# A change to a kernel

A Trainium2 kernel in raw Bass. Each change is traced through the code before it is run; then its result is given, and at the end why.

## The inputs

From the reference program:

~~~python
D_MODEL = 1024
BATCH = 1
SEQ = 512
DEPTH = 2
N_MIXERS = 2
N_A_LAYERS = (DEPTH + 1) // 2
N_B_LAYERS = DEPTH // 2
GDN_HEADS = 8
GDN_DK = 128
GDN_DV = 128
GDN_CONV = 4
GDN_CHUNK = 64
GDN_HK = GDN_HEADS * GDN_DK
GDN_HV = GDN_HEADS * GDN_DV
GDN_IN = 2 * GDN_HK + 2 * GDN_HV + 2 * GDN_HEADS
GDN_CONV_CH = 2 * GDN_HK + GDN_HV
DSW_GROUPS = ((128, 1), (512, 4), (2048, 16))
DSW_N_GROUPS = len(DSW_GROUPS)
DSW_HEADS = 8
DSW_DH = 64
DSW_HG = DSW_HEADS * DSW_DH
DSW_IN = 3 * DSW_N_GROUPS * DSW_HG
REL_BUCKETS = 32
REL_MAX_DIST = 2048
REL_HEADS = DSW_N_GROUPS * DSW_HEADS
FFN_HIDDEN = -(-8 * D_MODEL // (3 * 256)) * 256
RMS_EPS = 1e-6
HEAD_DIM = 64
ROPE_THETA = 10000.0
NORM_EPS = 1e-6
NEG = -1e30
BRANCH_W = D_MODEL // 2
N_BRANCH = 4
NSA_HEADS = BRANCH_W // HEAD_DIM
NSA_KV = 2
NSA_R = NSA_HEADS // NSA_KV
CMP_LEN = 32
CMP_STRIDE = 16
CMP_HIDDEN = 256
SEL_LEN = 64
SEL_TOPK = 16
NSA_WINDOW = 512
SEL_Q_CHUNK = 32
FORCE_BONUS = 1e3
SWA_KV = 2
Q_BLOCK = 128
def setup_inputs(seed=0):
    out = dict(first_inputs(seed))
    for name, value in second_inputs(seed + 1).items():
        if name != "x":
            out[name + "_2"] = value
    return out
def setup_inputs(seed=0):
    import zlib
    import numpy as np
    out = dict(_drawn_inputs(seed))
    spreads = {}
    factors = {'norm_mix': 2.973,
     'gdn_out_norm': 4.472,
     'dsw_q_norm': 27.738,
     'dsw_k_norm': 21.986,
     'swa_sinks_2': 200.0,
     'conv_b_2': 200.0,
     'conv_ln_b_2': 200.0,
     'ffn_conv_b_2': 69.671,
     'norm_ffn': 6.61,
     'rel_bias': 3.225,
     'norm_mix_pre_2': 4.893,
     'norm_mix_post_2': 28.946,
     'norm_ffn_pre_2': 13.969,
     'norm_ffn_post_2': 28.574,
     'nsa_cmp_pos_2': 60.165,
     'conv_ln_g_2': 64.0,
     'pool_scale_2': 11.294,
     'nsa_cmp_w1_2': 2.726}
    for name, (base, spread) in spreads.items():
        noise = np.random.default_rng([zlib.crc32(name.encode()), seed]).standard_normal(out[name].shape)
        drawn = base * np.exp(spread * noise) if base else spread * noise
        out[name] = jnp.asarray(drawn.astype(out[name].dtype))
    for name, factor in factors.items():
        out[name] = (out[name] * factor).astype(out[name].dtype)
    return out
~~~

## The kernel

This version passes the check below. Parts that the changes do not touch are left out, as marked.

~~~python
import math
from contextlib import ExitStack, contextmanager
import numpy as np
import concourse.bass as bass
from concourse import mybir
from concourse.alu_op_type import AluOpType as ALU
F32 = mybir.dt.float32
ACT = mybir.ActivationFunctionType
LOG_AND_EXP, GELU, SILU = 6, 11, 18
NEG_TOP = -3.0e38
AX = mybir.AxisListType
ds = bass.ds
P = 128
S = 512
D = 1024
KT = D // P
TT = S // P
# ... lines 18 to 20 left out
GH, GDK, GCONV, GC = 8, 128, 4, 128
# ... lines 22 to 24 left out
LEVELS = 7
HC = GC // 2
# ... lines 27 to 44 left out
    scaled = np.log(d / np.float32(exact)) / np.float32(math.log(2048 / exact))
    large = exact + (scaled * np.float32(BUCKETS - exact)).astype(np.int32)
    return np.where(dist < exact, dist, np.minimum(large, BUCKETS - 1))
def constant_tables():
    p = np.arange(P)
    row, col = p[:, None], p[None, :]
# ... lines 51 to 54 left out
    levels = []
    near, far = row % HC, col[:, :HC]
# ... lines 57 to 102 left out
    def __init__(self, engine, sem, base=0):
        self.engine, self.sem, self.base, self.n = engine, sem, base, 0
# ... lines 105 to 108 left out
class Core:
    def __init__(self, nc, ctx, ins, out):
# ... lines 111 to 116 left out
        self.kept = nc.dram_tensor("residual", (P, KT, S), F32, kind="Internal").ap()
        self.first_weights = ctx.enter_context(nc.semaphore("first_window_weights"))
        sb = lambda name, shape: ctx.enter_context(nc.sbuf_tensor(name, shape, F32))
# ... lines 120 to 125 left out
        self.cond = sb("cond", [P, KT])
        self.halves_added = sb("halves_added", [P, 16])
        self.gains = sb("modulated_gains", [P, DEPTH * 2 * KT])
        self.ident = sb("ident", [P, P])
# ... lines 130 to 135 left out
        self.ps = ctx.enter_context(nc.psum_tensor("psum", [P, 8, 512], F32))
# ... lines 137 to 147 left out
        bank, used = self.banks[self.turn], self.banks[1 - self.turn]
# ... lines 149 to 158 left out
def stream_weights(sp, c, steps, loads, loaded, done, first=0, ahead=0):
# ... lines 160 to 164 left out
def multiply_steps(pe, c, steps, dmas, loaded, done, freed, tiles, kt, weights, moving, ready=None, ready_from=0,
                   first=0, landed=0):
# ... lines 167 to 184 left out
def set_up(c, ring, w_ab, resets, scalars):
    nc, ins = c.nc, c.ins
    rows = []
    def vectors(name, ap, half=None):
# ... lines 189 to 203 left out
    loads, at = [], 0
# ... lines 205 to 221 left out
    with c.stage(x_rows=[P, TT, D]) as (block, sems, x_rows):
        (cond_loaded, vecs_loaded, cleared, turned, copied, cond_ready, squared, rooted) = sems[:8]
# ... lines 224 to 226 left out
        row, cond_rows = x_rows[:, 0, 0:512], c.slots[0][0:KT, 2 * D:2 * D + P]
# ... lines 228 to 319 left out
ADA_REST = ADA_TILES - ADA_FIRST
ADA_ROWS = 4
ADA_LATE = ADA_REST - ADA_ROWS
class Modulation:
    WIDE, CENTRE = P // 2, P // 2 - 1
    def __init__(self, c, sems, rows=5, columns=7):
        self.c, self.rows, self.columns = c, rows, columns
        self.spaced, self.multiplied, self.kept, self.turned, self.biased = sems
# ... lines 328 to 368 left out
    def __init__(self, c, sems, diagonal, gain, shift=None, bank=0):
        self.c, self.diagonal, self.gain, self.shift, self.bank = c, diagonal, gain, shift, bank
        self.diagonal_ready, self.spread, self.scaled, self.ready = sems
# ... lines 372 to 395 left out
class RowStats:
    LAST = KT - 2
    def __init__(self, c, sems, square, total, bank):
        self.c, self.square, self.total, self.bank = c, square, total, bank
# ... lines 400 to 441 left out
        self.loaded, self.done, self.freed, self.before = loaded, done, freed, before
        self.first = before.get("first", 0)
# ... lines 444 to 446 left out
    def sync(self, sp, ahead=0):
# ... lines 448 to 498 left out
class SevenProducts:
    BLOCKS = 4
# ... lines 501 to 503 left out
    HALF = S // 2
    KH = FT // 2
    CHUNKS = ((0, 4), (4, 4), (8, 3))
# ... lines 507 to 512 left out
        self.before = 0
# ... lines 514 to 516 left out
    def operand(self, hidden, name, k):
        at = {"b11": 0, "b21": 0, "b22": 1, "t3": 1}
        if name in at:
            far = name in ("b21", "b22")
# ... lines 521 to 526 left out
    def sync(self, sp, load_in, load_out, ahead=False):
# ... lines 528 to 576 left out
        c, nc, at = self.c, self.c.nc, slice(q * self.HALF, (q + 1) * self.HALF)
# ... lines 578 to 622 left out
        def products(s, bank, hidden, k0, kc, begin, end, folds, first=False):
# ... lines 624 to 696 left out
    def sum_hidden(self, dve, i):
        nc = self.c.nc
        near, far = self.hidden[:, ds(i, 1), :], self.hidden[:, ds(i + self.KH, 1), :]
# ... lines 700 to 709 left out
    def combine(self, dve, n, bank, half, full, c1, c2):
# ... lines 711 to 713 left out
        near, far = slice(0, self.HALF), slice(self.HALF, S)
# ... lines 715 to 744 left out
class LayerAhead:
    HALVES = 2 * ADA_FIRST
    def __init__(self, c, ctx, layer, tile, scratch):
        sb = lambda name, shape: ctx.enter_context(c.nc.sbuf_tensor(name, shape, F32))
        self.c, self.layer, self.scratch = c, layer, scratch
        self.tile = tile.rearrange("p (h k) n -> p h k n", h=2)
        self.scaled = sb("tile_rows", [P, ADA_FIRST, S])
# ... lines 752 to 756 left out
        self.half_loaded = (near_loaded, far_loaded)
# ... lines 758 to 788 left out
    def scale_rows(self, dve, q, u, part):
        c, nc = self.c, self.c.nc
        to = self.scaled[:, ds(q, 1), :]
        if part == 0:
            dve.wait_ge(self.half_loaded[u], q * 16 + 16)
        for at in (2 * part, 2 * part + 1):
            k = 4 * u + at
            row, col = self.tile[:, u, at:at + 1, :], c.cond[:, k:k + 1]
# ... lines 797 to 804 left out
    def sum_tiles(self, pe):
        c, nc = self.c, self.c.nc
        pe.wait_ge(self.link, KT * ADA_FIRST)
        for j in range(ADA_FIRST):
            for t in range(4):
                last = nc.tensor.matmul(c.ps[:, 2, 4 * j + t:4 * j + t + 1], self.scaled[:, j, t * P:(t + 1) * P], c.ones[:, 0:1],
                                        start=True, stop=True)
        last.then_inc(self.summed, 1)
    def add_bias(self, dve):
        c, nc, n = self.c, self.c.nc, 4 * ADA_FIRST
        at, b = 4 * ADA_TILES * self.layer, c.column("b_ada") + 4 * ADA_TILES * self.layer
# ... lines 816 to 819 left out
def swiglu(c, layer, ahead=None):
    nc = c.nc
    w_in, w_out = c.ins["w_ffn_in"][layer, :, :], c.ins["w_ffn_out"][layer, :, :]
    with c.nc.sbuf_tensor(f"ffn_hidden{layer}", [P, FT, S], F32) as hidden:
# ... lines 824 to 911 left out
                def tiles(i, q=None, u=None, first=0):
                    for s in range(first, 2):
                        ffn.combine_in(dve, i, s, gate[:, s, :], up[:, s, :])
                        if q is not None:
                            ahead.scale_rows(dve, q, u, s)
                        dve.wait_ge(ffn.combined, i * 8 + (4 * s + 12))
                        dve.wait_ge(gated, i * 2 + (s + 1))
                        nc.vector.tensor_tensor(hidden[:, ds(i + s * ffn.KH, 1), :], up[:, s, :], gate[:, s, :], ALU.mult
                                                ).then_inc(ffn.multiplied, 1)
                    ffn.sum_hidden(dve, i)
# ... lines 922 to 948 left out
def write_out(c):
    nc = c.nc
    with c.stage(x_rows=[P, TT, D]) as (block, sems, x_rows):
        turned, copied, stored = sems[:3]
# ... lines 953 to 971 left out
def gdn_rows(c, layer, decay_rows, decay_cols, ring, w_ab, resets, scalars):
    nc = c.nc
    G, E, B = range(3)
    with c.stage(stacked=[P, S], work=[GH, 4, S], root=[P, S]) as (block, sems, stacked, work, root):
# ... lines 976 to 980 left out
        row = ring[1][:, 0, :]
# ... lines 982 to 1039 left out
        def _(dve):
# ... lines 1041 to 1058 left out
            dve.wait_ge(turned, 1)
# ... lines 1060 to 1070 left out
class HeadProducts(SevenProducts):
# ... lines 1072 to 1084 left out
        nc, b, at = self.c.nc, lambda j: self.block(self.c.slots[pair], j), n * 8 + 4 * pair
# ... lines 1086 to 1100 left out
    def multiply(self, pe, n, pair, which, first=False):
        c, nc, at = self.c, self.c.nc, n * 8 + 4 * pair
# ... lines 1103 to 1129 left out
    def put(self, to, at, x, y):
        self.c.nc.vector.tensor_tensor(to[..., at], x, y, ALU.add).then_inc(self.combined, 1)
    def combine_early(self, dve, n, pair, c1, c2):
        nc, p, at, step = self.c.nc, self.product, n * 8 + 4 * pair, n * 2 + pair
        u2, u3, u4 = (self.work[:, j, :] for j in range(3))
        near = slice(0, self.HALF)
# ... lines 1136 to 1144 left out
    def combine_late(self, dve, n, pair, c1, c2):
        nc, p, at, step = self.c.nc, self.product, n * 8 + 4 * pair, n * 2 + pair
        u2, u3, u4 = (self.work[:, j, :] for j in range(3))
        far = slice(self.HALF, S)
# ... lines 1149 to 1153 left out
def gdn_heads(c, st, decay_rows, decay_cols):
    nc = c.nc
    G, E, B = range(3)
    with c.stage(two_qkv=[P, 2, 3, S], root=[P, 2, S], picks=[GH, 2, P], hot=[GH, GH], chunkmask=[P, P]) as (
# ... lines 1158 to 1234 left out
        def _(act):
# ... lines 1236 to 1246 left out
            def begin(n, s):
                filter_tile(n, s, 0)
                filter_tile(n, s, 1)
                nc.scalar.activation(picks[:, s, :], c.ones[0:GH, :], ACT.Copy, scale=hot[:, ds(n, 1)]).then_inc(picked, 1)
# ... lines 1251 to 1255 left out
            def head(n, s, follow):
# ... lines 1257 to 1270 left out
                nc.scalar.activation(st["qd"][:, ds(n, 1), :], c.ps[:, 6, :].unsqueeze(1), ACT.Exp).then_inc(grown_ready, 1)
                act.wait_ge(grown_ready, n + 1)
                nc.scalar.activation(st["ends"][:, ds(n, 1), :], st["qd"][:, ds(n, 1), GC - 1:S:GC], ACT.Copy).then_inc(ends_ready, 1)
# ... lines 1274 to 1284 left out
        def _(dve):
            cw = c.column("gdn_conv")
            dve.sem_inc(freed, 2)
# ... lines 1288 to 1303 left out
            def head(n, s, follow):
# ... lines 1305 to 1322 left out
                nc.vector.tensor_tensor(st["qd"][:, ds(n, 1), :], st["qd"][:, ds(n, 1), :], qkv[:, 0:1, :], ALU.mult).then_inc(q_decayed, 1)
# ... lines 1324 to 1326 left out
                link.do(nc.vector.tensor_tensor(decay, decay,
                                                chunkmask[:, :].unsqueeze(1).to_broadcast([P, TT, P]), ALU.mult))
# ... lines 1329 to 1331 left out
                for t in range(TT):
                    at = slice(t * P, (t + 1) * P)
                    nc.vector.tensor_scalar(st["kbg"][:, ds(n, 1), at], c.ps[:, 5, at], decay_cols[:, t, ds(n + 2 * GH, 1)], None, ALU.mult)
                    nc.vector.tensor_scalar(st["kd"][:, ds(n, 1), at], c.ps[:, 5, at], decay_cols[:, t, ds(n + 3 * GH, 1)], None, ALU.mult)
                dve.wait_ge(v_turned, n + 1)
                for t in range(TT):
                    at = slice(t * P, (t + 1) * P)
                    nc.vector.tensor_scalar(st["vb"][:, ds(n, 1), at], c.ps[:, 6, at], decay_cols[:, t, ds(n + 1 * GH, 1)], None, ALU.mult)
                if follow:
                    seven.combine_early(dve, n + 1, 1, raw[2], z(n + 1))
                    seven.combine_late(dve, n + 1, 1, raw[2], z(n + 1))
                dve.wait_ge(products, n + 1)
# ... lines 1344 to 1350 stand in the diff
            seven.sum_inputs(dve, None)
            seven.combine_early(dve, 0, 0, raw[0], raw[1])
            seven.combine_late(dve, 0, 0, raw[0], raw[1])
            convolve(0, 0, (0, 1))
# ... lines 1355 to 1361 left out
def gdn_core(c, layer, st, tu, uu):
    nc = c.nc
    HALF = GH // 2
    nw, og = st["lt"], st["qd"]
    with c.stage(levels=[P, LEVELS, HC], masked=[P, 2, S], pairs=[P, 2, S], inner=[P, 2, S], scaled=[P, ADA_LATE, S],
                 stats=[P, 3, GH]) as (block, sems, levels, masked, pairs, inner, scaled, stats):
# ... lines 1368 to 1376 stand in the diff
        stats_of_x = RowStats(c, sems[30:34], pairs, normed[:, 0, :], FFN_BANK)
        state = masked[:, :, :].rearrange("p a (h d) -> p (a h) d", d=P)
        v_new = inner[:, :, :].rearrange("p a (h d) -> p (a h) d", d=P)
# ... lines 1380 to 1385 stand in the diff
        pair_of = [pairs[:, b // 2, (b % 2) * W:(b % 2 + 1) * W] for b in range(4)]
# ... lines 1387 to 1393 stand in the diff
        def _(sp):
            sp.dma_start(levels[:, :, :], c.const("levels").rearrange("p (l n) -> p l n", l=LEVELS)).then_inc(consts, 16)
            sp.dma_start(c.x[:, :, :], c.kept).then_inc(x_back, 16)
            for j in range(ADA_LATE):
                for half in range(2):
                    if j:
                        sp.wait_ge(taken, 2 * (j - 1) + half + 1)
                    sp.dma_start(tile[:, half, :, :], columns(c.ins["w_ada"][0, :, :], (ADA_FIRST + ADA_ROWS + j) * 512, 512)
                                 [:, half * (KT // 2):(half + 1) * (KT // 2), :]).then_inc(half_loaded[half], 16)
            sp.wait_ge(taken, 2 * ADA_LATE)
            sp.wait_ge(x_done, (LAST + 1) * GH)
            sp.wait_ge(next_cleared, 1)
            first_ffn_weights(c, sp, layer)
            out.sync(sp)
        @block.gpsimd
# ... lines 1409 to 1415 stand in the diff
                j = i * GH + h
                if j >= 4:
                    pool.wait_ge(x_done, j - 3)
                nc.gpsimd.tensor_tensor(tiles(mask_of[h % 4]), lower[:, h, :, 0:HC],
                                        levels[:, i + 1:i + 2, :].to_broadcast([P, TT, HC]), ALU.mult).then_inc(mask_ready, 1)
            pool.sem_inc(next_cleared, 1)
            pool.wait_ge(consts, 16)
            for h in range(PAIRS_AHEAD):
                pair(h)
            for h in range(GH):
                mask(0, h)
                if h + PAIRS_AHEAD < GH:
                    pair(h + PAIRS_AHEAD)
            for i in range(1, LAST):
                for h in range(GH):
# ... lines 1431 to 1436 stand in the diff
            keep_busy(c, pe, 0, CORE_BUSY)
            def turn(h):
# ... lines 1439 to 1447 stand in the diff
                if i < LAST:
                    pe.wait_ge(mask_ready, j + 1)
                if i == 0:
                    pe.wait_ge(t_begun, h + 1)
                else:
                    pe.wait_ge(tu_ready, j - GH + 1)
                if j >= 2:
# ... lines 1455 to 1484 stand in the diff
                    at = slice(t * P, (t + 1) * P)
# ... lines 1486 to 1492 stand in the diff
                                                start=True, stop=True)
                last.then_inc(ada_summed, 1)
            turn(0)
            turn(1)
            for i in range(LAST):
# ... lines 1498 to 1500 left out
                    if h >= 1:
                        outer_products(i, h - 1)
                    if i == 0 and h + 2 < GH:
                        turn(h + 2)
# ... lines 1505 to 1512 stand in the diff
                    keys(h - 2)
            def values(n, f):
                at = slice(n * P, (n + 1) * P)
                if n:
                    pe.wait_ge(s_ready, 2 * n - 1 + f)
                else:
                    pe.wait_ge(tu_ready, (LAST + 1) * GH)
                for j in range(HALF):
                    h = f * HALF + j
                    to = c.ps[:, f, j * P:(j + 1) * P]
                    last = nc.tensor.matmul(to, uu[:, h, at], st["vb"][:, h, at], start=True, stop=(n == 0))
                    if n:
                        last = nc.tensor.matmul(to, nw[:, h, at], state[:, h, :], start=False, stop=True)
                last.then_inc(v_done, 1)
            def outputs(n, f):
                at = slice(n * P, (n + 1) * P)
# ... lines 1529 to 1533 left out
                for j in range(HALF):
                    h = f * HALF + j
                    to = c.ps[:, 2 + f, j * P:(j + 1) * P]
                    if n:
                        nc.tensor.matmul(to, st["qd"][:, h, at], state[:, h, :], start=True, stop=False)
                    last = nc.tensor.matmul(to, st["qk"][:, h, at], v_new[:, h, :], start=(n == 0), stop=True)
                last.then_inc(o_done, 1)
            def updates(n, f):
                at = slice(n * P, (n + 1) * P)
                for j in range(HALF):
                    h = f * HALF + j
                    last = nc.tensor.matmul(c.ps[:, 4 + f, j * P:(j + 1) * P], st["kd"][:, h, at], v_new[:, h, :],
                                            start=True, stop=True)
                last.then_inc(s_done, 1)
            def turn_out(n, f):
# ... lines 1549 to 1553 left out
                for j in range(HALF):
                    last = nc.tensor.transpose(c.ps[:, 6 + f, j * P:(j + 1) * P], normed[:, f, j * P:(j + 1) * P], c.ident[:, :])
                last.then_inc(o_turned, 1)
            pe.wait_ge(w_copied, GH)
            for n in range(NCH + 1):
                if n < NCH:
                    values(n, 0)
                if n:
# ... lines 1562 to 1567 stand in the diff
                if n < NCH - 1:
                    updates(n, 0)
                if n < NCH:
                    outputs(n, 1)
# ... lines 1572 to 1582 left out
                    last.then_inc(out.done, 1)
            stats_of_x.tensor(pe)
            keep_busy(c, pe, 2, 2)
        @block.scalar
# ... lines 1587 to 1593 stand in the diff
                if j >= 2:
                    act.wait_ge(yz_done, j - 1)
                nc.scalar.activation(inner_of[h % 2][at, :], c.ps[at, h % 2, 0:W], ACT.Copy).then_inc(x_copied, 1)
            start(0)
            start(1)
            for i in range(LAST):
                for h in range(GH):
                    copy_inner(i, h)
                    if i == 0 and h + 2 < GH:
                        start(h + 2)
# ... lines 1604 to 1609 stand in the diff
            def copy_values(n, f):
                act.wait_ge(v_done, 2 * n + f + 1)
                if n:
                    act.wait_ge(s_done, 2 * n - 1 + f)
                nc.scalar.activation(v_new[:, f * HALF:(f + 1) * HALF, :],
                                     c.ps[:, f, :].rearrange("p (h d) -> p h d", d=P), ACT.Copy).then_inc(v_copied, 1)
# ... lines 1616 to 1620 left out
            def roots(n, f):
# ... lines 1622 to 1624 left out
                hs = slice(f * HALF, (f + 1) * HALF)
# ... lines 1626 to 1631 left out
                    roots(n, f)
            out.scalar(act, stats_of_x)
        @block.vector
        def _(dve):
# ... lines 1636 to 1658 stand in the diff
                if at == 0:
                    dve.wait_ge(half_loaded[half], i * 16 + 16)
                if k == 0:
                    nc.vector.tensor_scalar(to, row, col, None, ALU.mult).then_inc(ada_link, 1)
                else:
                    dve.wait_ge(ada_link, i * KT + k)
                    nc.vector.scalar_tensor_tensor(to, row, col, to, ALU.mult, ALU.add).then_inc(ada_link, 1)
                if at == KT // 2 - 1:
                    dve.wait_ge(ada_link, i * KT + (k + 1))
# ... lines 1668 to 1674 stand in the diff
                    start(h + PAIRS_AHEAD)
                level(i, h)
                j -= ADA_FROM
                if 0 <= j < ADA_SLOTS:
                    for r in range(j * ROWS // ADA_SLOTS, (j + 1) * ROWS // ADA_SLOTS):
# ... lines 1680 to 1682 left out
            nc.vector.tensor_tensor(c.mod[:, at:at + 4 * ADA_LATE], c.ps[:, 3, 0:4 * ADA_LATE], c.vec[:, b + at:b + at + 4 * ADA_LATE], ALU.add
# ... lines 1684 to 1686 left out
            def advance(n, f):
                dve.wait_ge(s_done, 2 * n + f + 1)
                hs = slice(f * HALF, (f + 1) * HALF)
                if n == 0:
                    nc.vector.tensor_copy(state[:, hs, :], c.ps[:, 4 + f, :].rearrange("p (h d) -> p h d", d=P)).then_inc(s_ready, 1)
                    return
                for j in range(HALF):
                    h = f * HALF + j
                    last = nc.vector.scalar_tensor_tensor(state[:, h, :], state[:, h, :], st["ends"][:, h, n:n + 1],
                                                          c.ps[:, 4 + f, j * P:(j + 1) * P], ALU.mult, ALU.add)
                last.then_inc(s_ready, 1)
            def normalise(n, f):
                hs = slice(f * HALF, (f + 1) * HALF)
# ... lines 1700 to 1709 left out
                nc.vector.tensor_tensor(normed[:, f, :].rearrange("p (h d) -> p h d", d=P),
                                        c.ps[:, 2 + f, :].rearrange("p (h d) -> p h d", d=P),
                                        stats[:, 2, hs].unsqueeze(2).to_broadcast([P, HALF, P]), ALU.mult).then_inc(norm_ready, 1)
            def gate(n, f):
                hs, at = slice(f * HALF, (f + 1) * HALF), slice(n * P, (n + 1) * P)
                gain = c.column("gdn_out_norm")
                dve.wait_ge(o_turned, 2 * n + f + 1)
                nc.vector.scalar_tensor_tensor(og[:, hs, at], c.ps[:, 6 + f, :].rearrange("p (h d) -> p h d", d=P),
                                               c.vec[:, gain:gain + 1], st["z"][:, hs, at], ALU.mult, ALU.mult).then_inc(gated, 1)
# ... lines 1719 to 1727 left out
            dve.wait_ge(x_back, 16)
            out.vector(dve, add_gated(c, layer, 2), stats_of_x)
def gated_deltanet(c, layer):
    nc = c.nc
    with ExitStack() as ctx:
        sb = lambda name, shape: ctx.enter_context(nc.sbuf_tensor(name, shape, F32))
        st = {"z": sb("silu_z", [P, GH, S]), "qd": sb("q_decayed", [P, GH, S]), "qk": sb("qk_decayed", [P, GH, S]),
              "lt": sb("l_transposed", [P, GH, S]), "kbg": sb("keys_beta_decay", [P, GH, S]),
# ... lines 1736 to 1755 left out
class WindowProducts(SevenProducts):
# ... lines 1757 to 1768 left out
        at = 4 * max(g - 1, 0)
# ... lines 1770 to 1776 left out
        nc, b, at = self.c.nc, lambda j: self.block(self.c.slots[m % 2], j), 4 * (m - 1)
# ... lines 1778 to 1782 left out
        nc, b, at = self.c.nc, lambda j: self.block(self.c.slots[m % 2], j), 4 * (m - 1)
# ... lines 1784 to 1787 left out
        bank, half = self.PLACE[r]
        return self.c.ps[:, bank, half * self.HALF:(half + 1) * self.HALF]
    def moving(self, m, name, k):
        if name[0] == "t":
            return self.sums_in[:, int(name[1]) - 1, k, :]
        far, half = name in ("b21", "b22"), name == "b22"
        return self.h_of[m // (WH // 2)][:, k + far * (KT // 2), half * self.HALF:(half + 1) * self.HALF]
    def multiply(self, pe, m, which):
        c, nc, at, g = self.c, self.c.nc, 4 * (m - 1), m // (WH // 2)
# ... lines 1797 to 1818 left out
        nc, p, at = self.c.nc, self.product, 4 * (m - 1)
# ... lines 1820 to 1829 left out
        nc, p, at = self.c.nc, self.product, 4 * (m - 1)
# ... lines 1831 to 1845 left out
def window_attention(c, layer, scratch, biases, o_groups, neg_max, sums, tile):
    nc = c.nc
    NP = WH // 2
    NM, NR = WG * NP, WG * NP * TT
    with c.stage(square=[P, 2, S], root=[P, 2, 8], key_root=[P, S], q_two=[P, 2, S], k_two=[P, 2, S], v_rows=[P, 2, TT, P],
# ... lines 1851 to 1861 left out
        half_loaded = (near_loaded, far_loaded)
# ... lines 1863 to 1865 left out
        LAST = NM - 1
# ... lines 1867 to 1893 left out
        def _(sp):
            def load_half(j, half):
                if j:
                    sp.wait_ge(taken, 2 * (j - 1) + half + 1)
                w = columns(c.ins["w_ada"][1, :, :], (ADA_FIRST + j) * 512, 512)
                sp.dma_start(tile[:, half, :, :], w[:, half * (KT // 2):(half + 1) * (KT // 2), :]).then_inc(half_loaded[half], 16)
# ... lines 1900 to 1925 left out
        def _(pe):
# ... lines 1927 to 1984 left out
            def scores(r):
                m = r // TT
                b, first, nk = keys(r)
# ... lines 1988 to 1998 left out
            def attend(r):
                m = r // TT
                b, first, nk = keys(r)
# ... lines 2002 to 2012 left out
            def turn(r):
                b, first, nk = keys(r)
# ... lines 2015 to 2138 left out
        def _(dve):
# ... lines 2140 to 2165 left out
            def scale_part(r):
                j, b = r // TT, r % TT
                half = b // 2
                to = scaled[:, j % 2, :]
# ... lines 2170 to 2173 left out
                for k in range(2 * b, 2 * b + 2):
                    col, row = c.cond[:, k:k + 1], tile[:, half, k % (KT // 2), :]
# ... lines 2176 to 2218 left out
def window_combine(c, o_groups, neg_max, sums, o):
    nc = c.nc
    WO = 8 * P
    with c.stage(order=[P, WO + 8], mine=[P, 2, TT, 2, WH, TT], weights=[P, WG, TT, WH], top=[P, TT, WH], total=[P, TT, WH],
                 wide=[P, 2, WG, TT, 2, 64], part=[P, 3, S]) as (block, sems, order, mine, weights, top, total, wide, part):
        (consts, masked, ordered, dve_link, differed, exped, weighed, widened, spread, scaled, added, pool_added, next_cleared, x_back) = sems[:14]
# ... lines 2225 to 2274 left out
        def _(dve):
# ... lines 2276 to 2303 left out
            for pair in range(4):
                for g in range(WG):
# ... lines 2306 to 2309 left out
                    to = (o[:, pair, :], part[:, 0, :], part[:, 1 + pair % 2, :])[g]
# ... lines 2311 to 2319 left out
def dilated_attention(c, layer, ahead, scratch):
    nc = c.nc
    with ExitStack() as ctx:
        sb = lambda name, shape: ctx.enter_context(nc.sbuf_tensor(name, shape, F32))
# ... lines 2324 to 2332 left out
    at = c.column(name)
# ... lines 2334 to 2359 left out
    sems = c.next_sems()
    for s, tile in enumerate(compressed_weights(c)):
        sp.wait_ge(done, FT + 3 * SevenProducts.PAIRS + 1 + s)
        for half in range(2):
# ... lines 2364 to 2366 left out
class AttendProducts(SevenProducts):
# ... lines 2368 to 2384 left out
        nc, b, at = self.c.nc, lambda j: self.block(self.c.slots[slot], j), 4 * q
# ... lines 2386 to 2390 left out
        nc, b, at = self.c.nc, lambda j: self.block(self.c.slots[slot], j), 4 * q
# ... lines 2392 to 2396 left out
    def moving(self, name, k):
        if name[0] == "t":
            return self.sums_in[:, int(name[1]) - 1, k, :]
        far, half = name in ("b21", "b22"), name == "b22"
        return self.c.h[:, k + far * (KT // 2), half * self.HALF:(half + 1) * self.HALF]
    def multiply(self, pe, q, slot, far_free):
        c, nc, at = self.c, self.c.nc, 4 * q
# ... lines 2404 to 2422 left out
    def combine_pair(self, dve, q, done, count, t):
        nc, p, at = self.c.nc, self.product, 4 * q
        u2, u3, u4 = (self.work[:, j, :] for j in range(3))
        c1, c2, near, far = self.raw[:, t, :], self.raw[:, t + 1, :], slice(0, self.HALF), slice(self.HALF, S)
# ... lines 2427 to 2440 left out
def attend(c, layer, gates, w1, o_nsa, o_swa, sums_in):
# ... lines 2442 to 2452 left out
    RING = 3
# ... lines 2454 to 2464 left out
        at = br * 8 + g * 4
# ... lines 2466 to 2471 left out
    with c.stage(w2=[P, 2, 2, 64], rope=[P, 2, S], band=[P, 2 * P], causal=[P, S],
# ... lines 2473 to 2491 left out
        after = c.next_sems()
# ... lines 2493 to 2499 left out
        def _(sp):
# ... lines 2501 to 2503 left out
            def swap_halves(g, j):
                for i, t in enumerate(ROPED):
# ... lines 2506 to 2515 left out
                    for block_of in range(4):
                        to, at = 32 * block_of, 32 * (block_of ^ 1)
# ... lines 2518 to 2736 left out
        def _(act):
# ... lines 2738 to 2779 left out
            for g in range(GROUPS):
# ... lines 2781 to 2785 left out
                for t in range(NR + 2):
# ... lines 2787 to 2798 left out
                    if t < NR:
# ... lines 2800 to 2802 left out
                        for a in range(2):
                            for i in range(len(tiles)):
                                st = stats[:, :, t % RING, a, i:i + 1]
# ... lines 2806 to 2822 left out
        def _(dve):
# ... lines 2824 to 2844 left out
            for g in range(GROUPS):
# ... lines 2846 to 2866 left out
                for t in range(NR + 1):
# ... lines 2868 to 2871 left out
                    if t < NR:
                        w, tiles = rounds[t]
                        n, br = len(tiles), tiles[0][0]
                        st = stats[:, :, t % RING, :, 0:n]
# ... lines 2876 to 2901 left out
                    if t >= 1:
# ... lines 2903 to 2905 left out
                        st = stats[:, :, u % RING, :, 0:n]
# ... lines 2907 to 2934 left out
class SevenSteps(SevenProducts):
# ... lines 2936 to 2945 left out
    def operand(self, name, k):
        N = KT // 2
        if name in ("b11", "b21", "b22"):
            far = name in ("b21", "b22")
# ... lines 2950 to 2952 left out
    def sum_inputs(self, dve, n):
# ... lines 2954 to 2960 left out
        to, a, b = of[n]
# ... lines 2962 to 3006 left out
def conv_pool_gates(c, layer, o_conv, o_pool, gates, sums_in):
    nc, w_in, w_gate = c.nc, c.ins["w_in_2"], c.ins["w_gate_2"]
    CT = BW // P
    PAD, PPAD = CONVW - 1, POOLW[-1] - 1
    GLU, POOL, SEVEN, STEPS = CT, CT // 2, 20, 22
    FIRST_GATE = GLU + POOL
# ... lines 3013 to 3202 left out
    def __init__(self, c, sems, out, gain, square, total, diagonal, next_norm=True):
# ... lines 3204 to 3441 left out
        nc.scalar.activation(self.z(n), y, ACT.Copy, scale=self.post(n)).then_inc(self.late_kept, 1)
# ... lines 3443 to 3469 left out
    at = (2 * D if n < KT // 2 else 0) + n % 2 * D
# ... lines 3471 to 3478 left out
        kept, taken, squared, crossed, summed, out_near, out_far, next_cleared = sems[6:14]
# ... lines 3480 to 3667 left out
def conv_ffn(c, layer, late_room, sums_in):
    nc = c.nc
    w_up, w_down = c.ins["ffn_w_up_2"], c.ins["ffn_w_down_2"]
    with c.nc.sbuf_tensor(f"conv_ffn_hidden{layer}", [P, FT, S], F32) as hidden:
# ... lines 3672 to 3757 left out
def second_block(c):
    nc = c.nc
    for layer in range(DEPTH):
        with ExitStack() as ctx:
            sb = lambda name, shape: ctx.enter_context(nc.sbuf_tensor(f"{name}{layer}", shape, F32))
# ... lines 3763 to 3766 left out
            sb = lambda name, shape: branches.enter_context(nc.sbuf_tensor(f"{name}{layer}", shape, F32))
# ... lines 3768 to 3799 left out
~~~

## The check

Each version is built for the chip and then run in the instruction-level simulator with its race detector on. The run must end, and the outputs must be finite and agree with the reference within bounds. A version can fail by a data race, a semaphore race, a deadlock, NaN or inf, wrong values, a read of memory that it has not written, or a refusal by the build. The simulator fills memory that was never written with NaN and refuses most reads of bytes that still belong to an earlier tile.

## Change 1, to the kernel above

~~~diff
--- before.py
+++ after.py
@@ -1344,7 +1344,7 @@
                 flat = decay.rearrange("p t n -> p (t n)")
                 nc.vector.tensor_tensor(st["qk"][:, ds(n, 1), :], c.ps[:, 7, :], flat, ALU.mult)
                 made = c.ps[:, 4, :].rearrange("p (t n) -> p t n", t=TT)
-                near, far = (st["lt"][half, ds(n, 1), :].rearrange("p a (t n) -> p (a t) n", t=TT) for half in (slice(0, HC), slice(HC, P)))
+                near, far = (st["lt"][half, ds(n, 1), :].rearrange("p a (t n) -> p (a t) n", t=TT) for half in (slice(HC, P), slice(0, HC)))
                 nc.vector.tensor_tensor(near, made[0:HC, :, :], decay[0:HC, :, :], ALU.mult)
                 nc.vector.tensor_tensor(far[:, :, 0:HC], made[HC:P, :, HC:P], decay[HC:P, :, HC:P], ALU.mult).then_inc(freed, 1)
             dve.wait_ge(c.x_kept, 16)
@@ -1368,9 +1368,9 @@
         normed, tile = scaled[:, 0:2, :], c.slots[1][:, :].rearrange("p (a k n) -> p a k n", a=2, k=KT // 2)
         (mask_ready, pair_ready, started, turned, x_done, x_copied, yz_done, cleared, tu_ready,
          w_done, w_copied, v_done, v_copied, o_done, squared, summed, rooted, inverted, norm_ready, o_turned, gated,
-         s_done, s_ready) = sems[:23]
+         s_done, s_ready, widened) = sems[:24]
         consts, t_begun = sems[28:30]
-        x_back = sems[41]
+        x_back, pool_link = sems[41:43]
         half_loaded, (taken, ada_link, ada_summed, ada_biased, next_cleared) = sems[34:36], sems[36:41]
         out = ProjectOut(c, lambda n: columns(c.ins["gdn_w_out"][0, :, :], n * P, P), GH, lambda k: og[:, k, :],
                          sems[24:26], sems[26], sems[27])
@@ -1380,6 +1380,7 @@
         square = pairs
         LAST = LEVELS - 2
         BLOCKS = (slice(0, HC), slice(HC, P))
+        CROSSED = ((BLOCKS[0], BLOCKS[1]), (BLOCKS[1], BLOCKS[0]))
         W = TT * HC
         CHUNKS = [slice(t * HC, (t + 1) * HC) for t in range(TT)]
         mask_of = [masked[:, b // 2, (b % 2) * W:(b % 2 + 1) * W] for b in range(4)]
@@ -1387,7 +1388,9 @@
         inner_of = [inner[:, b, 0:W] for b in range(2)]
         lower = st["lt"][:, :, :].rearrange("p h (t n) -> p h t n", t=TT)
         full = uu.rearrange("p h (t n) -> p h t n", t=TT)
-        PAIRS_AHEAD, ADA_FROM, ADA_SLOTS = 3, 4, 40
+        at_of = [slice(b * W, (b + 1) * W) for b in range(2)]
+        PAIRS_AHEAD, ADA_FROM, ADA_SLOTS = 3, 1, 36
+        POOL_ROW = ADA_LATE - 1
         def tiles(ap):
             return ap.rearrange("p (t n) -> p t n", t=TT)
         @block.sync
@@ -1409,7 +1412,7 @@
         def _(pool):
             def pair(h):
                 if h >= 4:
-                    pool.wait_ge(started, h - 3)
+                    pool.wait_ge(turned, h - 3)
                 nc.gpsimd.tensor_tensor(tiles(pair_of[h % 4]), lower[:, h, :, 0:HC],
                                         levels[:, 0:1, :].to_broadcast([P, TT, HC]), ALU.mult).then_inc(pair_ready, 1)
             def mask(i, h):
@@ -1431,6 +1434,20 @@
                     mask(i, h)
                 if i == 1:
                     nc.gpsimd.memset(full[:, :, :, 0:HC], 0.0).then_inc(cleared, 1)
+            to = scaled[:, POOL_ROW, :]
+            for k in range(KT):
+                half, at = k // (KT // 2), k % (KT // 2)
+                row, col = tile[:, half, at, :], c.cond[:, k:k + 1]
+                if at == 0:
+                    pool.wait_ge(half_loaded[half], ADA_LATE * 16)
+                nc.gpsimd.tensor_scalar(row if k else to, row, col, None, ALU.mult).then_inc(pool_link, 1)
+                if k:
+                    pool.wait_ge(pool_link, 2 * k)
+                    nc.gpsimd.tensor_tensor(to, to, row, ALU.add).then_inc(pool_link, 1)
+                if at == KT // 2 - 1:
+                    pool.wait_ge(pool_link, 2 * k + 1)
+                    pool.wait_ge(taken, 2 * POOL_ROW + half)
+                    pool.sem_inc(taken, 1)
         @block.tensor
         def _(pe):
             pe.sem_inc(out.done, 2)
@@ -1439,9 +1456,13 @@
                 pe.wait_ge(started, h + 1)
                 if h >= 2:
                     pe.wait_ge(t_begun, h - 1)
+                first, place = pair_of[h % 4], at_of[h % 2]
                 for at in CHUNKS:
                     for b in BLOCKS:
-                        last = nc.tensor.matmul(c.ps[b, 6 + h % 2, at], tu[b, h, 1, at], c.ident[b, b], start=True, stop=True)
+                        nc.tensor.matmul(c.ps[b, 6, place.start + at.start:place.start + at.stop], first[b, at], c.ident[b, b], start=True, stop=True)
+                    for b, other in CROSSED:
+                        last = nc.tensor.matmul(c.ps[other, 7, place.start + at.start:place.start + at.stop], c.ident[b, b], first[b, at],
+                                                start=True, stop=True)
                 last.then_inc(turned, 1)
             def inner_product(i, h):
                 j = i * GH + h
@@ -1455,30 +1476,32 @@
                     pe.wait_ge(x_copied, j - 1)
                 for t, at in enumerate(CHUNKS):
                     if i < LAST:
-                        for b in BLOCKS:
-                            last = nc.tensor.matmul(c.ps[b, h % 2, at], mask_of[h % 4][b, at], tu[b, h, 0, at], start=True, stop=True)
+                        for b, other in CROSSED:
+                            last = nc.tensor.matmul(c.ps[b, h % 2, at], mask_of[h % 4][other, at], tu[other, h, 0, at], start=True, stop=True)
                     else:
-                        last = nc.tensor.matmul(c.ps[HC:P, h % 2, at], lower[0:HC, h, t, HC:P], tu[0:HC, h, 0, at], start=True, stop=True)
+                        last = nc.tensor.matmul(c.ps[HC:P, h % 2, at], lower[HC:P, h, t, HC:P], tu[HC:P, h, 0, at], start=True, stop=True)
                 last.then_inc(x_done, 1)
             def outer_products(i, h):
-                j, bank = i * GH + h, 2 + h % 4
+                j, bank, place = i * GH + h, 2 + h % 4 // 2 * 2, at_of[h % 2]
                 pe.wait_ge(x_copied, j + 1)
                 if j >= 4:
                     pe.wait_ge(tu_ready, j - 3)
                 x = inner_of[h % 2]
                 if i < LAST:
                     for at in CHUNKS:
-                        for b in BLOCKS[0:1] if i == LAST - 1 else BLOCKS:
-                            nc.tensor.matmul(c.ps[b, bank, at], tu[b, h, 1, at], x[b, at], start=True, stop=True)
-                    for t, at in enumerate(CHUNKS):
+                        to = slice(place.start + at.start, place.start + at.stop)
+                        for b, other in CROSSED:
+                            nc.tensor.matmul(c.ps[other, bank, to], tu[b, h, 1, at], x[b, at], start=True, stop=True)
                         for b in BLOCKS:
-                            last = nc.tensor.matmul(c.ps[b, bank, W + t * HC:W + (t + 1) * HC], x[b, at], tu[b, h, 1, at], start=True, stop=True)
+                            last = nc.tensor.matmul(c.ps[b, bank + 1, to], x[b, at], tu[b, h, 1, at], start=True, stop=True)
                 else:
-                    for t, at in enumerate(CHUNKS):
-                        last = nc.tensor.matmul(c.ps[0:HC, bank, at], x[HC:P, at], full[HC:P, h, t, HC:P], start=True, stop=True)
+                    for at in CHUNKS:
+                        to = slice(place.start + at.start, place.start + at.stop)
+                        last = nc.tensor.matmul(c.ps[0:HC, bank, to], x[HC:P, at], tu[HC:P, h, 1, at], start=True, stop=True)
                 last.then_inc(yz_done, 1)
             def keys(h):
                 pe.wait_ge(tu_ready, LAST * GH + (h + 1))
+                pe.wait_ge(widened, h + 1)
                 if h >= 2:
                     pe.wait_ge(w_copied, h - 1)
                 for t in range(1, TT):
@@ -1486,7 +1509,8 @@
                     last = nc.tensor.matmul(c.ps[:, 6 + h % 2, at], st["kbg"][:, h, at], uu[:, h, at], start=True, stop=True)
                 last.then_inc(w_done, 1)
             def sum_tiles():
-                pe.wait_ge(ada_link, KT * ADA_LATE)
+                pe.wait_ge(ada_link, KT * POOL_ROW)
+                pe.wait_ge(pool_link, 2 * KT - 1)
                 for j in range(ADA_LATE):
                     for t in range(4):
                         last = nc.tensor.matmul(c.ps[:, 3, 4 * j + t:4 * j + t + 1], scaled[:, j, t * P:(t + 1) * P], c.ones[:, 0:1],
@@ -1505,8 +1529,6 @@
             for h in range(GH + 2):
                 if h < GH:
                     inner_product(LAST, h)
-                if h == GH:
-                    sum_tiles()
                 if 1 <= h <= GH:
                     outer_products(LAST, h - 1)
                 if h >= 2:
@@ -1562,6 +1584,8 @@
                     turn_out(n - 1, 0)
                 if n < NCH:
                     values(n, 1)
+                    if n == 0:
+                        sum_tiles()
                     outputs(n, 0)
                 if n:
                     turn_out(n - 1, 1)
@@ -1587,7 +1611,7 @@
         def _(act):
             def start(h):
                 act.wait_ge(turned, h + 1)
-                nc.scalar.activation(tu[:, h, 0, :], c.ps[:, 6 + h % 2, 0:W], ACT.Copy).then_inc(t_begun, 1)
+                nc.scalar.activation(tu[:, h, :, :], c.ps[:, 6:8, at_of[h % 2]], ACT.Copy).then_inc(t_begun, 1)
             def copy_inner(i, h):
                 j, at = i * GH + h, slice(0, P) if i < LAST else BLOCKS[1]
                 act.wait_ge(x_done, j + 1)
@@ -1604,6 +1628,12 @@
             for h in range(GH + 2):
                 if h < GH:
                     copy_inner(LAST, h)
+                    if h == 0:
+                        act.wait_ge(cleared, 1)
+                    act.wait_ge(tu_ready, (LAST - 1) * GH + (h + 1))
+                    for b in BLOCKS:
+                        last = nc.scalar.activation(full[b, h, :, b], tiles(tu[b, h, 1, :]), ACT.Copy)
+                    last.then_inc(widened, 1)
                 if h >= 2:
                     act.wait_ge(w_done, h - 1)
                     nc.scalar.activation(nw[:, h - 2, P:S], c.ps[:, 6 + h % 2, P:S], ACT.Copy, scale=-1.0).then_inc(w_copied, 1)
@@ -1636,23 +1666,17 @@
             dve.sem_inc(out.freed, 2)
             def start(h):
                 dve.wait_ge(pair_ready, h + 1)
-                nc.vector.tensor_tensor(tiles(tu[:, h, 1, :]), levels[:, LEVELS - 1:LEVELS, :].to_broadcast([P, TT, HC]),
-                                        tiles(pair_of[h % 4]), ALU.subtract).then_inc(started, 1)
+                first = tiles(pair_of[h % 4])
+                nc.vector.tensor_tensor(first, levels[:, LEVELS - 1:LEVELS, :].to_broadcast([P, TT, HC]),
+                                        first, ALU.subtract).then_inc(started, 1)
             def level(i, h):
-                j, bank = i * GH + h, 2 + h % 4
+                j, bank, place = i * GH + h, 2 + h % 4 // 2 * 2, at_of[h % 2]
                 dve.wait_ge(yz_done, j + 1)
-                if i < LAST - 1:
-                    both = tu[:, h, :, :].rearrange("p a n -> p (a n)")
-                    nc.vector.tensor_tensor(both, both, c.ps[:, bank, :], ALU.subtract).then_inc(tu_ready, 1)
-                elif i == LAST - 1:
-                    nc.vector.tensor_tensor(tu[0:HC, h, 0, :], tu[0:HC, h, 0, :], c.ps[0:HC, bank, 0:W], ALU.subtract)
-                    if h == 0:
-                        dve.wait_ge(cleared, 1)
-                    for b in BLOCKS:
-                        last = nc.vector.tensor_tensor(full[b, h, :, b], tiles(tu[b, h, 1, :]), tiles(c.ps[b, bank, W:S]), ALU.subtract)
-                    last.then_inc(tu_ready, 1)
+                if i < LAST:
+                    both = tu[:, h, :, :]
+                    nc.vector.tensor_tensor(both, both, c.ps[:, bank:bank + 2, place], ALU.subtract).then_inc(tu_ready, 1)
                 else:
-                    nc.vector.tensor_scalar(full[0:HC, h, :, HC:P], tiles(c.ps[0:HC, bank, 0:W]), -1.0, None, ALU.mult).then_inc(tu_ready, 1)
+                    nc.vector.tensor_scalar(full[0:HC, h, :, HC:P], tiles(c.ps[0:HC, bank, place]), -1.0, None, ALU.mult).then_inc(tu_ready, 1)
             def scale_row(i, k):
                 half, at = k // (KT // 2), k % (KT // 2)
                 to, row, col = scaled[:, i:i + 1, :], tile[:, half, at:at + 1, :], c.cond[:, k:k + 1]
@@ -1668,7 +1692,7 @@
                     dve.sem_inc(taken, 1)
             for h in range(PAIRS_AHEAD):
                 start(h)
-            ROWS = KT * ADA_LATE
+            ROWS = KT * POOL_ROW
             for j in range((LAST + 1) * GH):
                 i, h = j // GH, j % GH
                 if i == 0 and h + PAIRS_AHEAD < GH:
~~~

### Trace

1. Hunks in order.
- `near, far` in `gdn_heads`: the two partition halves of `st["lt"]` swap. `near` becomes partitions 64..127, `far` 0..63.
- Semaphores: `widened` = sems[23], `pool_link` = sems[42].
- `CROSSED`, `at_of`, `ADA_FROM` 4→1, `ADA_SLOTS` 40→36, `POOL_ROW = ADA_LATE - 1`.
- `pair` waits on `turned` instead of `started`.
- Pool scales the last ada row: `scaled[:, POOL_ROW, :]`, `tile`, `taken`, `pool_link`.
- `turn`: reads `pair_of`, writes banks 6 and 7.
- `inner_product`, `outer_products`: crossed blocks; the outer products' results in banks 2/3 or 4/5, at a half by h parity.
- `keys` waits `widened`; `sum_tiles` waits `pool_link` and moves after `values(0,1)`.
- ACT `start` copies two banks into `tu[:, h, :, :]`; ACT does the widening into `full`.
- DVE `start` works in place; `level` subtracts over two banks; `ROWS = KT * POOL_ROW`.

2. Constants. LEVELS=7, LAST=5, GH=8, KT=8, TT=4, HC=64, W=256. ADA_TILES and ADA_FIRST are left out, so ADA_LATE is not printed; `stats` and `scaled` shapes are unchanged. Semaphore indices: `sems[24:26]`, 26, 27 belong to `out`; 28:30, 30:34, 34:36, 36:41 are used; 41 and 42 follow. Index 23 was free in the printed lines and 42 is new. The size of `sems` is not printed.

3. `gdn_heads` write. `near = made[0:HC] * decay[0:HC]` has inputs on partitions 0..63 and output on 64..127. `made` is PSUM, `decay` SBUF, both starting at partition 0; the output starts in quadrant 2. The old `far` already moved 64.. to `slice(HC,P)` unshifted; now both shift by 64. Does the engine permit an output quadrant different from the input? The vector page's held rule speaks separately of input and output start quadrants, and the old core line `full[0:HC, h, :, HC:P]` had no shift. The existing code writes `far[:, :, 0:HC]` from columns HC:P, the same partitions. The vector page's held model compares inputs with the last input, outputs with the last output, so the two are independent; the compiler check concerns input start partitions only. Legal as far as stated.

4. Layout after the swap. `lower[64:128, h, t, 0:64]` and columns 64:128 hold near (row block 0, all 128 columns); `lower[0:64, h, t, 0:64]` holds the second diagonal block. `levels` table: "levels" is built with `near, far = row % HC, col[:, :HC]`, the same on both partition halves, so masks are position-symmetric between halves. The table's last level (identity) likewise uses row % HC. Good.

5. The chain. `pair_of` = lower-cols-0:64 times level 0, so partitions 0..63 hold block 1's and 64..127 block 0's. DVE `start` makes `first = I - pair` in place, then increments `started`. PE `turn` takes `first[b, at]`: `matmul(ps[b,6], lhsT=first[b], ident[b,b])` gives first.T on b. The crossed one: `matmul(ps[other,7], lhsT=ident[b,b], rhs=first[b])` gives first of b on the other half. So tu[b,0] = transpose of the first at b; tu[other,1] = first at b. Hence tu[:,0] on partitions 0..63 is block 1's transpose, and on 64..127 block 0's; tu[:,1] is in natural order: 0..63 block 0, 64..127 block 1.

6. What were the old roles? Old: tu[b,1] = first (untransposed), tu[b,0] = its transpose. `inner = mask[b].T @ tu[b,0]`; `c.ps[b, W..] = x.T @ tu[b,1]` updates slot 1, `tu1.T @ x` updates slot 0. New inner: `ps[b] = mask[other].T @ tu[other,0]`: mask[other] holds block b and tu[other,0] holds block b. So x on b is block b. Outer: `ps[other, bank] = tu[b,1].T @ x[b]`, block b landing on other: matches tu[:,0]. `ps[b, bank+1] = x[b].T @ tu[b,1]` matches tu[:,1]. The level subtraction `both - ps[:, bank:bank+2, place]` maps bank→slot 0, bank+1→slot 1. Consistent.

7. Last level. Old: `lhsT=lower[0:HC, h, t, HC:P]`, `tu[0:HC,0]` block 0's. New: `lower[HC:P, .., HC:P]` is near's far columns, and `tu[HC:P,0]` block 0's transpose. Output on HC:P. Then `x[HC:P].T @ tu[HC:P,1]`, block 1's slot, previously `full[HC:P, h, t, HC:P]`, the same value: `full[b, h, :, b] = tu[b, h, 1]`. Output to partitions 0..63, written by `full[0:HC, h, :, HC:P]` with -1. Values agree.

8. Is slot 0 of block 0 now updated at i = LAST-1? Yes, all are; old skipped block 1's only. Banks at that level: both halves are written, so the DVE read of [128] is covered.

9. Banks. h%4: 0,1 → bank 2 (and 3); 2,3 → bank 4 (and 5). h=0 uses columns 0:256, h=1 256:512 of the same banks 2 and 3. So question: does PE write h=1's products while DVE reads h=0's in bank 2? PE `outer_products(i,1)` waits `x_copied >= j+1` and, for j >= 4, `tu_ready >= j-3`. For j=1, DVE `level(0,0)` waits `yz_done >= 1`, and reads `c.ps[:, 2:4, 0:256]`. PE order: outer(0,0) increments `yz_done` to 1; next turn(2), inner_product(0,2), outer(0,1), which waits `x_copied >= 2`. Nothing there waits for `tu_ready >= 1`. inner_product(0,2) waits `mask_ready >= 3`, `t_begun >= 3`, and `x_copied >= j-1 = 1`. outer(0,1) then writes ps[:,2:4, 256:512] while DVE may still read 0:256 of the same banks.

10. Is there any other path? outer(0,1) needs x_copied=2 from ACT `copy_inner(0,1)`, which waits `x_done >= 2`; for j>=2 copy_inner waits `yz_done >= j-1`, none on `tu_ready`. t_begun(3) needs `turned` 3, which needs `started` 3 from DVE. DVE order: start(0..2), then at j=0 start(3), then level(0,0). So `started >= 3` precedes level(0,0) and orders nothing after it. For middle trip j=9 (i=1,h=1): inner_product waits `tu_ready >= j-GH+1 = 2`; outer(1,1) waits `tu_ready >= 6`; DVE's level(1,0), j=8, raises it to 9. Before that, inner_product(1,2), j=10, waits tu_ready >= 3. No wait demands 9. Last trip j=47 waits tu_ready >= 44, while level j=46 raises 47.

11. The PSUM page states that TensorE writing and VectorE reading one bank and 32-partition quadrant at once raises `PSUM_COLLISION`, even at disjoint columns. So nothing orders `c.ps[other, 2, 256:512]` (PE, h=1) against `c.ps[:, 2:4, 0:256]` (DVE, h=0). In the old code, bank 2+h%4 was separate per h, so consecutive heads never met. Banks 6/7 have the same form: `turn(1)` writes columns 256:512 of banks 6 and 7 after waiting only `started >= 2`, as `t_begun` is waited for only at h >= 2, while ACT `start(0)` copies columns 0:256 once `turned >= 1`. turn(0) and turn(1) are back to back on PE; ACT's read of bank 6 can fall within turn(1)'s writes.

12. Bytes themselves are disjoint: only the bank is shared. Whether the detector compares by bank is not in the printed code; the check's race kind counts a PSUM bank conflict. The old `keys(h-2)` writing bank 6+h%2 against ACT copying the other is per bank, which shows how the old layout kept banks apart.

13. Remaining places. Pair reuse: `pair(h+4)` waits `turned >= h+1`, after PE read `first`; closed. `keys(0)` in bank 6 follows all turns, copied before. sum_tiles in bank 3 after `values(0,1)`: `tu_ready >= 48` was waited in values(0,0), so levels' reads are over; outputs(0,1) into bank 3 follows at n=0, and the DVE bias read is in left-out lines.

14. Pool chain: the first `tensor_scalar` makes pool_link 1; for k=1, tensor_scalar makes 2, wait 2, add makes 3; final 2*KT-1 = 15. Consistent. The wait `taken >= 2*POOL_ROW + half` is met: DVE makes 2*POOL_ROW, and Pool adds. Loads of j=POOL_ROW wait `taken` 2*(j-1)+half+1, after DVE's own. `tensor_scalar` with col from `cond` is SBUF only. `row` overwrite is in `tile`, released by `taken`. Pool's wait for the k=4 add (9) precedes taken. Closed.

15. `widened`: `full[b,h,:,b]` waits `cleared` and `tu_ready >= 32+h+1`, the LAST-1 level of that head. The level-5 DVE write goes to a disjoint block, `full[0:HC,:,HC:P]`; the memset of columns 0:HC only does not touch it. Keys waits both. `values` reads uu after w_copied 8. Closed.

16. Weighing. Data flow is consistent. The fault is the shared bank: PE writes the neighbour head's half of banks 6/7 and 2..5 while ACT or DVE reads the other half with no wait between. The first met is turn(1) against ACT start(0); outer(0,1) against level(0,0) comes later. The forecast is a data race through a PSUM bank conflict; the remaining doubt is whether the detector tests whole banks.

Verdict before the run: it fails with a data race (chance of passing: 40 in 100).

### Result

The version failed with a data race.

~~~text
PsumBankConflict: PSUM bank conflict (core 0): Activation READ(psum) and the earlier PE WRITE(psum) both use PSUM bank 6, partitions 0-31, and nothing orders them: the earlier instruction is PE instruction #783 and engine Activation is only synchronized with PE instructions through #770.
Prior Instruction I-2465 :  PE Matmult out=[dt.float32@psum_set+3520:[[4096, 64], [1, 64]]] in=[dt.float32@ident_set:[[128, 64], [1, 64]], dt.float32@pairs_2245_set+448:[[1024, 64], [1, 64]]] start_tensor_calc=True stop_tensor_calc=True tile_size=(64, 64) tile_position=(0, 0) 
Current Instruction I-4149 : ACT Activation wait:S[bank0_3]>=1 out=[dt.float32@weight_slot0_set:[[4096, 128], [1, 512]]] in=[dt.float32@psum_set+3072:[[4096, 128], [512, 2], [1, 256]], 0, 1, 0] func=ActivationFunctionType.Copy  update:S[bank0_29]++1
~~~

## Trying a fix

Steps 9 to 12 found it: ACT's `start(0)` (I-4149) reads bank 6 while PE #783, `turn(1)`, writes it at column 448, ordered only through #770. Turns need every earlier copy; outer products need alternating bank pairs and a wait for level `j - 2`.

~~~diff
--- before.py
+++ after.py
@@ -1455,6 +1455,6 @@
             def turn(h):
                 pe.wait_ge(started, h + 1)
-                if h >= 2:
-                    pe.wait_ge(t_begun, h - 1)
+                if h >= 1:
+                    pe.wait_ge(t_begun, h)
                 first, place = pair_of[h % 4], at_of[h % 2]
                 for at in CHUNKS:
@@ -1483,8 +1483,8 @@
                 last.then_inc(x_done, 1)
             def outer_products(i, h):
-                j, bank, place = i * GH + h, 2 + h % 4 // 2 * 2, at_of[h % 2]
+                j, bank, place = i * GH + h, 2 + h % 2 * 2, at_of[h % 4 // 2]
                 pe.wait_ge(x_copied, j + 1)
-                if j >= 4:
-                    pe.wait_ge(tu_ready, j - 3)
+                if j >= 2:
+                    pe.wait_ge(tu_ready, j - 1)
                 x = inner_of[h % 2]
                 if i < LAST:
@@ -1671,5 +1671,5 @@
                                         first, ALU.subtract).then_inc(started, 1)
             def level(i, h):
-                j, bank, place = i * GH + h, 2 + h % 4 // 2 * 2, at_of[h % 2]
+                j, bank, place = i * GH + h, 2 + h % 2 * 2, at_of[h % 4 // 2]
                 dve.wait_ge(yz_done, j + 1)
                 if i < LAST:
~~~

Each turn now follows the ACT copy of the head before. Consecutive outer products use banks 2/3 and 4/5 in turn, and reuse follows the DVE level two back, so no bank is read and written together. The new waits name only work whose inputs PE has already issued, so no cycle appears. The remaining risk is the moved `sum_tiles` in bank 3, whose later guards lie in left-out lines, or another hidden fault. Chance of passing: 84 in 100.

The patched version failed with a data race.

~~~text
RaceCondition: Single-core race (core 0)
WRITE(weight_slot0) without proper synchronization with prior op READ(weight_slot0) which is PE instruction #1914, but this WRITE is only synchronized with PE instructions through #1913. The current op is SDMA packets on HWDGE queue of SP (qSPDynamicHW) engines 0,1,2,3,4,5,6,7,8,9,10,11,12,13,14,15 (#79 on engine 0).
Prior Instruction I-3848 :  PE Matmult wait:S[bank0_8]>=45 out=[dt.float32@psum_set+1280:[[4096, 64], [1, 64]]] in=[dt.float32@weight_slot0_set+265472:[[4096, 64], [1, 64]], dt.float32@inner_2246_set+65536:[[1024, 64], [1, 64]]] start_tensor_calc=True stop_tensor_calc=True tile_size=(64, 64) tile_position=(64, 0) 
[cut]
~~~

### A second try, on top of the first

The bank conflict is gone; a race it hid now shows. Prior I-3848, PE #1914, waits for 45: that is `outer_products(LAST, 6)`, `j` = 46. It reads `tu[HC:P, h, 1, at]` in `weight_slot0`, while the SP write is ordered only through #1913. SP waits `x_done` 48 before `first_ffn_weights`, but PE issues inner product 47 before outer products 46 and 47. Change 1 set it off by making that last product read `tu` instead of `full`; the later DMA likely fills the slot. ACT's new copies into `full` read `tu` too, under `widened`. The message is cut after the prior instruction. SP must wait for both last readers: `yz_done` 48, which implies the old wait, and `widened` 8.

~~~diff
--- before.py
+++ after.py
@@ -1405,5 +1405,6 @@
                                  [:, half * (KT // 2):(half + 1) * (KT // 2), :]).then_inc(half_loaded[half], 16)
             sp.wait_ge(taken, 2 * ADA_LATE)
-            sp.wait_ge(x_done, (LAST + 1) * GH)
+            sp.wait_ge(yz_done, (LAST + 1) * GH)
+            sp.wait_ge(widened, GH)
             sp.wait_ge(next_cleared, 1)
             first_ffn_weights(c, sp, layer)
~~~

`yz_done` at 48 follows every PE read of `tu`, and `widened` at 8 follows every ACT read, so the weight load into slot 0 is ordered after both. Neither count depends on a load that SP issues later, so no deadlock arises. `taken` already guards slot 1 against Pool and DVE. What remains is a fault in left-out lines around the moved `sum_tiles`, in bank 3 or in the `scaled` rows. Chance of passing: 86 in 100.

The patched version passed the check.

The runs confirm that the bank conflict is gone and that nothing ordered SP's write to `weight_slot0` after a PE read of `tu`. The patch cures both, though it was not run on a chip. No run tested `outer_products`/`level` or `widened` alone. Given up: a turn overlapping the previous head's copy, outer products overlapping levels `j - 3` and `j - 2`, and an earlier load. The message names `weight_slot0` as what the DMA writes; that `out.sync(sp)` issues it is inferred, since the body of that method is left out.

## Why change 1 failed

The rule that the first message enforces, and that the Trainium skill's PSUM page states, is that two engines need an order between them on one bank and quadrant, disjoint columns included. The kernel before used `6 + h % 2` and `2 + h % 4`, so neighbouring heads never met. A run on a chip could go wrong where the two overlap in time: the page says a colliding TensorE write and ScalarE read raise `PSUM_COLLISION`, and the reader mostly gets wrong data.

The second rule: a DMA into a slot must be ordered after the last reader, on each engine, of the bytes that it overwrites. `x_done` sufficed while the last outer products read `full`.

The trace in hindsight. The forecast was right. Step 11 decided it, naming `turn(1)` against `start(0)`, the pair reported. Step 9, "next turn(2)", is false: `turn(2)` belongs to trip h=0, and after `outer_products(0, 0)` comes `turn(3)`; the conclusion stands. Step 14, "the k=4 add (9) precedes taken", is false: the waits before `taken` are 7 (k=3) and 15 (k=7). Step 12's doubt, whether the detector compares banks, is settled. The second pair, `outer_products` against `level`, was never reported by a run; the patched version orders it. The trace missed that `sp.wait_ge(x_done, (LAST + 1) * GH)` no longer covers late reads of `tu`, which the first try's run then showed. Step 13, "the DVE bias read is in left-out lines", is false: the read of `c.ps[:, 3, 0:4 * ADA_LATE]` is printed, and only lines around it are left out. Steps 9 and 13 lean on left-out lines.

To carry over. When a change packs two heads' PSUM results into halves of one bank, check each engine's read against the PE write of the other half: in a shared quadrant, disjoint columns need the same wait as shared bytes, and where neighbouring heads share the bank, a wait that covers only the head two back no longer suffices. When it moves a last read to another tile, check the wait before that tile's slot is refilled.
